# A change to a kernel

A Trainium2 kernel in raw Bass. Each change is traced through the code before it is run; then its result is given, and at the end why.

## The inputs

From the reference program:

~~~python
D_MODEL = 1024
BATCH = 1
SEQ = 256
DEPTH = 2
N_META = 16
N_A_LAYERS = DEPTH // 2
N_B_LAYERS = DEPTH - N_A_LAYERS
POOL_WINDOWS = (2, 4, 8, 16)
N_POOL_GROUPS = len(POOL_WINDOWS)
POOL_GROUP_DIM = D_MODEL // N_POOL_GROUPS
HEAD_DIM = 64
N_Q_HEADS = D_MODEL // HEAD_DIM
N_KV_HEADS = max(1, N_Q_HEADS // 8)
GROUP = N_Q_HEADS // N_KV_HEADS
ATTN_DIM = N_Q_HEADS * HEAD_DIM
KV_DIM = N_KV_HEADS * HEAD_DIM
WINDOW = 128
BLOCK = 128
N_BUCKETS = 32
MAX_DISTANCE = 128
D_FF = (((8 * D_MODEL + 2) // 3 + 255) // 256) * 256
EPS = 1e-6
PAD_FRONT = (-N_META) % BLOCK
DEPTH_2 = 1
CHUNK = 64
P_DIM = 256
SB_HEAD_DIM = 64
SB_WIDTH = 3 * D_MODEL // 8
SB_HEADS = SB_WIDTH // SB_HEAD_DIM
SB_QBLOCK = 128
ML_HEADS = 4
ML_WIDTH = 3 * D_MODEL // 8
ML_HEAD_DIM = ML_WIDTH // ML_HEADS
CONV_K = 4
SGU_WIDTH = D_MODEL - SB_WIDTH - ML_WIDTH
SGU_GROUPS = 4
SGU_GROUP_DIM = SGU_WIDTH // SGU_GROUPS
SGU_BLOCK = 128
N_GROUPS = 4
EXPERTS_PER_GROUP = 8
TOP_K = 2
MOE_BLOCK = 512
def setup_inputs(seed=0):
    out = dict(first_inputs(seed))
    for name, value in second_inputs(seed + 1).items():
        if name != "x":
            out[name + "_2"] = value
    return out
def setup_inputs(seed=0):
    import zlib
    import numpy as np
    out = dict(_drawn_inputs(seed))
    spreads = {}
    factors = {'b_k': 8.0,
     'b_q': 3.921,
     'sinks': 8.0,
     'conv_b_2': 8.0,
     'igate_b_2': 64.0,
     'mnorm_g_2': 5.521,
     'sb_out_g_2': 3.532,
     'sgu_ln_g_2': 4.418,
     'sgu_ln_b_2': 21.963,
     'sgu_b_2': 5.511,
     'sgu_out_g_2': 4.475,
     'norm2_g_2': 2.727,
     'router_gb_2': 5.296,
     'router_eb_2': 8.0,
     'ple_norm_g_2': 64.0}
    for name, (base, spread) in spreads.items():
        noise = np.random.default_rng([zlib.crc32(name.encode()), seed]).standard_normal(out[name].shape)
        drawn = base * np.exp(spread * noise) if base else spread * noise
        out[name] = __import__('jax').numpy.asarray(drawn.astype(out[name].dtype))
    for name, factor in factors.items():
        out[name] = (out[name] * factor).astype(out[name].dtype)
    return out
~~~

## The kernel

This version passes the check below. Parts that the changes do not touch are left out, as marked.

~~~python
import numpy as np
import concourse.bass as bass
from concourse import mybir
from contextlib import ExitStack
F32 = mybir.dt.float32
F32R = mybir.dt.float32r
BF16 = mybir.dt.bfloat16
I32 = mybir.dt.int32
ACT = mybir.ActivationFunctionType
ALU = mybir.AluOpType
AX = mybir.AxisListType
P = 128
D = 1024
KD = D // P
N_META = 16
SEQ = 256
T = N_META + SEQ
NB = SEQ // P
# ... lines 19 to 23 left out
HD = 64
HEADS_PER_GROUP = 4
EPS = 1e-6
NEG = -1e30
SB_H = 6
SB_W = SB_H * HD
SB_C = SB_W // P
ML_H = 4
ML_D = 96
# ... lines 33 to 38 left out
FEW = 64
# ... lines 40 to 52 left out
FIRST = {}
_t = 0
for _name, _n, _ in STREAM:
    FIRST[_name] = _t
    _t += _n
SPLIT = [(_name, _p) for _name, _n, _ in STREAM if _name != "w_pool" for _p in range(2 * _n)]
SPLIT.insert(SPLIT.index(("w_q", 2)), ("w_kv", 0))
NUMBER = {_piece: _i for _i, _piece in enumerate(SPLIT)}
FIRST_PIECE = {_name: NUMBER[_name, 0] for _name, _ in SPLIT}
TRANSFERS = {"w_q": 4, "w_o": 4}
MORE, _more = {}, [0] * SLOTS
for _name, _n, _ in STREAM:
# ... lines 65 to 70 left out
NORMS = [("mixpre0", 8), ("mixpost0", 8), ("ffnpre0", 8), ("ffnpost0", 8), ("pre1", 8),
         ("mixpost1", 8), ("ffnpre1", 8), ("ffnpost1", 8), ("norm1", 8), ("sb_out", SB_C),
         ("norm2", 8), ("ple", 8), ("final", 8)]
NORM, SQ0 = {}, {}
_s = 0
for _i, (_name, _n) in enumerate(NORMS):
    NORM[_name], SQ0[_name] = _i, _s
    _s += _n
SUMMED = {"mixpost0": 4, "ffnpre0": 6, "ffnpost0": 7, "pre1": 6, "mixpost1": 7, "ffnpre1": 6, "ffnpost1": 7,
# ... lines 80 to 118 left out
def bass_two_blocks(nc, a, out):
    bias_rows = nc.dram_tensor("bias_rows", (NH, 3 * P), F32, kind="Internal").ap()
    ctx = ExitStack()
    with ctx:
# ... lines 123 to 125 left out
        def sem(name):
            if name not in sems:
                sems[name] = ctx.enter_context(nc.semaphore(name))
            return sems[name]
# ... lines 130 to 145 left out
        hs = sb("hs", [P, KD, T])
        mix = sb("mix", [P, KD, T])
# ... lines 148 to 156 left out
        ones = sb("ones", [P, P])
# ... lines 158 to 162 left out
        with ExitStack() as turn:
            xh = sb("xh", [P, 9, SEQ], F32R, turn)
            xl = sb("xl", [P, 9, SEQ], F32R, turn)
# ... lines 166 to 191 left out
        ps = ctx.enter_context(nc.psum_tensor("ps", [P, 8, 512], F32))
# ... lines 193 to 228 left out
        ob = take(ML_H, SEQ)
# ... lines 230 to 232 left out
        e1 = take(2, 3 * P)
        sp = take(2, 3 * P)
        aw = take(2, 3 * P)
        yaT = take(SB_C, SEQ)
        yb = take(ML_H, SEQ)
# ... lines 238 to 259 left out
        def V(name, i=0, rows=P):
            return vec[0:rows, VCOL[name] + i:VCOL[name] + i + 1]
        def R(name, n, at=0):
# ... lines 263 to 268 left out
        def ring_steps(eng, name, body, first=0, last=None):
# ... lines 270 to 302 left out
        def wait_hs(eng, k, c):
            eng.wait_ge(hs_add(c), k * (KD // 2) + c // 2 + 1)
# ... lines 305 to 319 left out
        def split_buffer(name, i, j):
            p = i * 2 + j if type(i) is int else 4 + j
            k = BUFFER[name, p]
            if k >= 2:
                high, low = third if k == 2 else fourth
                return high[:, :], low[:, :]
            return wh[:, k, :], wl[:, k, :]
# ... lines 327 to 354 left out
        def _(sp_):
            sp_.dma_start(hs[:, :, :], a["hT"]).then_inc(sem("hs_loaded"), 16)
# ... lines 357 to 429 left out
            sp_.wait_ge(sem("y_split"), 9)
            sp_.dma_start(wproj, a["w_proj"].rearrange("a p n -> p (a n)")).then_inc(sem("proj_loaded"), 16)
            for slot, i in ((0, 1), (1, 2), (2, 2), (3, 3)):
                done, count = tile_done("w_out", i)
                sp_.wait_ge(sem(done), count)
                experts(slot // CHUNKS, slot % CHUNKS)
            sp_.wait_ge(sem("wout_psum"), KD)
# ... lines 437 to 441 left out
            for i, count in ((0, (TEAMS - 2) * CHUNKS + 1), (1, (TEAMS - 1) * CHUNKS)):
                sp_.wait_ge(sem("chunk_used"), count)
                slot, _ = tile_at(FIRST["w_ple"] + i)
                sp_.dma_start(ring[:, slot, 0:4096], a["w_ple"][i:i + 1, :, :].rearrange("a p n -> p (a n)"))\
                   .then_inc(sem(f"tile_ready{slot}"), 16)
            for c in range(KD):
                sp_.wait_ge(sem("out_ready"), c + 1)
                sp_.dma_start(out[:, c, :], mix[:, c, 0:SEQ]).then_inc(sem("out_stored"), 16)
# ... lines 450 to 469 left out
        def residual_add(eng, k, cols, c):
            n = cols.stop - cols.start
            eng.wait_ge(sem("delta_ready"), k * KD + c + 1)
            eng.tensor_tensor(hs[:, c, cols], hs[:, c, cols], mix[:, c, 0:n], ALU.add).then_inc(hs_add(c), 1)
# ... lines 474 to 523 left out
        def _(pool):
            chain = Chain(pool, "pool_chain")
            pool.memset(ones[:, :], 1.0).then_inc(sem("ones_ready"), 1)
# ... lines 527 to 531 left out
            first = 2 * P
# ... lines 533 to 555 left out
            for s in range(2):
                pool.memset(zpre[s][0:ML_D, :, 0:3], 0.0).then_inc(sem("zpre_padded"), 1)
# ... lines 558 to 568 left out
            pool.wait_ge(sem("y_split"), 9)
# ... lines 570 to 579 left out
        def r_of(name):
            return rstd[:, NORM[name] % 2, :]
        def square(act, name, c, src, n, rows=P, **kw):
# ... lines 583 to 589 left out
            act.activation(square_at(name, c)[0:rows, 0:n], src, ACT.Square, **kw).then_inc(sem("sq_ready"), 1)
        def rsqrt(act, chain, name, width, n):
            r = r_of(name)[:, 0:n]
            act.wait_ge(sem("sq_used"), SQ0[name] + dict(NORMS)[name])
            chain(act.activation(r, ps[:, 6, 0:n], ACT.Ln, scale=1.0 / width, bias=EPS))
            act.activation(r, r, ACT.Exp, scale=-0.5).then_inc(sem("r_ready"), 1)
# ... lines 596 to 601 left out
        def split_hi(act, name, slot, rnd, i, j, size):
# ... lines 603 to 605 left out
            high, _ = split_buffer(name, i, j)
            for to, src in parts_of(name, high, ring[:, slot, j * size:(j + 1) * size], size):
                ins = act.activation(to, src, ACT.Copy)
            ins.then_inc(sem("hi_done"), 1)
        def split_lo(dve, name, slot, rnd, i, j, size):
            piece = NUMBER[name, i * 2 + j] if type(i) is int else i * 2 + (FIRST_PIECE[name] + j)
            dve.wait_ge(sem("hi_done"), piece + 1)
            high, low = split_buffer(name, i, j)
            w = ring[:, slot, j * size:(j + 1) * size]
            for (to, src), (h, _) in zip(parts_of(name, low, w, size), parts_of(name, high, w, size)):
                ins = dve.tensor_tensor(to, src, h.bitcast(F32), ALU.subtract)
            ins.then_inc(sem("lo_done"), 1)
        def kv_hi(act):
            act.wait_ge(sem("kv_loaded"), 6 * 16)
            buffer_free(act, "w_kv", 0, 0)
            act.activation(split_buffer("w_kv", 0, 0)[0], wkv, ACT.Copy).then_inc(sem("hi_done"), 1)
        def kv_lo(dve):
            dve.wait_ge(sem("hi_done"), NUMBER["w_kv", 0] + 1)
# ... lines 624 to 629 stand in the diff
            slot, rnd = tile_at(FIRST[name] + i)
            return [(slot, rnd, i, j, size) for j in range(2)]
        HEAD_PAIRS = NH // 2
        def keys_of(t):
            return (0, N_META + P) if t < 2 else (N_META, 2 * P)
        BY_HEAD = (0, 2, 1, 3)
        def score_bank(t):
            return ps[:, t % 2, t // 2 * SEQ:(t // 2 + 1) * SEQ]
        def weights_of(u, t):
            return lg[u % 4 // 2][:, u % 2 * 4 + t, :]
        def wo_out(act, c):
            act.wait_ge(sem("wo_psum"), c + 1)
            act.activation(mix[:, c, 0:SEQ], wo_bank(c), ACT.Identity, bias=V("b_o", c))\
               .then_inc(sem("mix_ready"), 1)
            square(act, "mixpost1", c, wo_bank(c), SEQ, bias=V("b_o", c))
        def conv_sigmoid(i):
            at = 4 + i % 2 * 2
            return mix[0:ML_D, at:at + 2, 0:SEQ]
        def sb_out_bank(c):
            return ps[:, 5 + c % 2 * 2, 0:SEQ]
        def y_chunks():
            return [(yaT[:, c, :], P) for c in range(SB_C)] + [(ycT[:, c, :], P) for c in range(NB)] \
                + [(yb[0:ML_D, h, :], ML_D) for h in range(ML_H)]
        def z_parts(parts, n):
            bank = ps[:, n % Z_BANKS, :]
            kind, i = parts
            if kind == "conv":
                return [(zpre[i // ML_H][0:ML_D, i % ML_H, 3:], bank[0:ML_D, 0:SEQ], ACT.Copy, {})]
            if kind == "ob":
                return [(ob[0:ML_D, i, :], bank[0:ML_D, 0:SEQ], ACT.Copy, {})]
            if kind == "gate":
                return [(gt[0:ML_H, i, :], bank[0:ML_H, 0:SEQ], ACT.Identity,
                         {"bias": V("fgate_b" if i else "igate_b", 0, ML_H)})]
            if kind == "qa":
                return [(qaT[:, i, :], bank[:, 0:SEQ], ACT.Copy, {"scale": HD ** -0.5})]
# ... lines 665 to 675 left out
        def ffn_act(act, chain, l, n, cols):
            gu, dn, pre, post = f"w_gu{l}", f"w_dn{l}", f"ffnpre{l}", f"ffnpost{l}"
            x = xhT if l == 0 else xh
            for c in range(KD):
                wait_hs(act, 2 * l, c)
                act.activation(x[:, c, 0:n], hs[:, c, cols], ACT.Copy, scale=V(pre, c)).then_inc(sem("xh_ready"), 1)
# ... lines 682 to 685 left out
            def silu(f, j):
                act.wait_ge(sem("gr_ready"), f + (l * NF + 1))
                act.activation(mix[:, 2 + j, 0:n], mix[:, j, 0:n], ACT.Silu).then_inc(sem("silu_ready"), 1)
# ... lines 689 to 700 left out
            def leave(c):
                act.wait_ge(sem("dn_psum"), 2 * (l * KD + c) + 2)
                act.activation(mix[:, c, 0:n], ps[:, 4 + c % 2, 0:n], ACT.Copy).then_inc(sem("mix_ready"), 1)
# ... lines 704 to 715 left out
        def _(act):
# ... lines 717 to 735 left out
            for c in range(KD):
                wait_hs(act, 1, c)
                act.activation(xh[:, c, :], hs[:, c, N_META:], ACT.Copy, scale=V("mixpre1", c)).then_inc(sem("xh_ready"), 1)
                square(act, "pre1", c, hs[:, c, :], T)
            kv_hi(act)
            for c in range(KD):
                act.activation(xkh[:, c, :], hs[:, c, :], ACT.Copy, scale=V("kv_norm", c)).then_inc(sem("xkh_ready"), 1)
# ... lines 743 to 790 left out
            for c in range(KD):
                act.wait_ge(sem("xn_ready"), c + 1)
                act.activation(xh[:, c, :], mix[:, c, 0:SEQ], ACT.Copy).then_inc(sem("xh_ready"), 1)
            products = iter(enumerate(x for outs in Z_OUT for x in outs))
            def leave(results):
                for parts in results:
                    n, _ = next(products)
# ... lines 798 to 801 left out
            def sgu_spread():
                act.wait_ge(sem("sgu_centred"), 1)
                act.activation(mix[:, 0:2, 0:SG_W], vc, ACT.Square).then_inc(sem("sgu_sq"), 1)
                act.wait_ge(sem("sgu_var"), 1)
                chain(act.activation(small[:, 8:16], small[:, 8:16], ACT.Ln, scale=1.0 / SG_D, bias=EPS))
                act.activation(small[:, 8:16], small[:, 8:16], ACT.Exp, scale=-0.5).then_inc(sem("sgu_r"), 1)
            def sgu_norm():
# ... lines 809 to 814 left out
                act.activation(small[:, 16:18], small[:, 16:18], ACT.Exp, scale=-0.5).then_inc(sem("sgu_yr"), 1)
            def sb_step(i):
                if i < SB_H:
# ... lines 818 to 823 left out
                    act.activation(e, e, ACT.Ln, bias=1.0).then_inc(sem("sb_ln"), 1)
                if 1 <= i <= SB_H:
# ... lines 826 to 828 left out
                    act.activation(aw[:, (i - 1) % 2, :], ps[:, 3 + (i - 1) % 2, 0:3 * P], ACT.Exp).then_inc(sem("sb_exp"), 1)
                if i >= 3 and i % 2 == 1:
# ... lines 831 to 833 left out
                    square(act, "sb_out", c, sb_out_bank(c), SEQ)
            def sigmoid(v):
                chain(act.activation(v, v, ACT.Exp, scale=-1.0))
                chain(act.activation(v, v, ACT.Ln, bias=1.0))
                return act.activation(v, v, ACT.Exp, scale=-1.0)
            for piece in range(14):
                leave(Z_OUT[piece][:-2])
                if piece < 12:
                    split_hi(act, "w_z", *halves("w_z", piece // 2 + 1, PIECE)[piece % 2])
                leave(Z_OUT[piece][-2:])
                if piece == 1:
                    act.preload_act_table_set("natural_log_exp_and_others")
                if piece == 3:
                    sgu_spread()
                if piece == 6:
                    sgu_norm()
                if piece == 9:
                    act.wait_ge(sem("yc_psum"), 1)
                    act.activation(ycT.rearrange("p a b -> p (a b)"), ps[:, 7, :], ACT.Copy).then_inc(sem("yc_ready"), 1)
                if piece >= SB_FIRST:
                    sb_step(piece - SB_FIRST)
                if piece == 8:
                    chain(act.activation(gt[0:ML_H, 2, :], gt[0:ML_H, 1, :], ACT.Abs))
                    chain(act.activation(gt[0:ML_H, 2, :], gt[0:ML_H, 2, :], ACT.Exp, scale=-1.0))
                    act.activation(gt[0:ML_H, 2, :], gt[0:ML_H, 2, :], ACT.Ln, bias=1.0).then_inc(sem("gate_ln"), 1)
                if piece == 10:
                    act.wait_ge(sem("gate_m"), 1)
                    act.activation(gt[0:ML_H, 6, :], gt[0:ML_H, 6, :], ACT.Exp, scale=-1.0).then_inc(sem("em_ready"), 1)
                if piece >= 10:
                    i = piece - 10
                    act.wait_ge(sem("conv_bounded"), i + 1)
                    sigmoid(conv_sigmoid(i)).then_inc(sem("conv_sig"), 1)
            rsqrt(act, chain, "sb_out", SB_W, SEQ)
            act.wait_ge(sem("ob_bounded"), 1)
# ... lines 868 to 878 stand in the diff
                if h >= 2:
                    act.wait_ge(sem("ml_num"), h - 1)
                for b, cols in ((0, slice(0, SEQ)), (1, slice(SEQ, 3 * P))):
                    act.activation(aw[:, h % 2, cols], sp[:, h % 2, cols], ACT.Exp, scale=-1.0,
# ... lines 883 to 889 stand in the diff
                if SB_C <= j < SB_C + NB:
                    act.wait_ge(sem("yc_ready"), 1)
                else:
                    act.wait_ge(sem("y_fin"), j + 1 if j < SB_C else j + 1 - NB)
                act.activation(xh[0:rows, j, :], src, ACT.Copy).then_inc(sem("yh_ready"), 1)
            ml_decay(0)
            ml_floor(0)
            ml_decay(1)
            ml_floor(1)
# ... lines 899 to 911 stand in the diff
                ml_square(h)
                y_high(SB_C + NB + h - 2)
                ml_rsqrt(h)
            for h in (2, 3):
                y_high(SB_C + NB + h)
            for i in range(1, 4):
                for x in halves("w_out", i, 9 * P):
                    split_hi(act, "w_out", *x)
            for c in range(KD):
                wait_hs(act, 4, c)
                square(act, "norm2", c, hs[:, c, N_META:], SEQ)
# ... lines 923 to 935 left out
            def gathered(n):
                act.wait_ge(sem("gathered"), 2 * n + 1)
                first = n % 2 * 4
                act.activation(xb[n // 2 % 2][:, first:first + 2, :].rearrange("p a n -> p (a n)"), ps[:, 5, :], ACT.Copy)\
                   .then_inc(sem("xb_ready"), 1)
            def extra(b):
                count = busiest(act, b)
                with act.If(count > FEW):
                    with act.Fori(0, ROUNDS - 1) as r:
                        over = Over(act, r, b)
                        over.wait("pe", "low gathered")
# ... lines 947 to 978 left out
            for c in range(KD):
                wait_hs(act, 5, c)
                act.activation(xh[:, c, :], hs[:, c, N_META:], ACT.Copy, scale=V("ple", c)).then_inc(sem("xh_ready"), 1)
# ... lines 982 to 986 left out
            for c in range(KD):
                act.wait_ge(sem("ple_scaled"), c + 1)
                act.activation(mix[:, c, 0:SEQ], mix[:, c, 0:SEQ], ACT.Sigmoid).then_inc(sem("ple_sig"), 1)
# ... lines 990 to 1002 left out
        def stay_busy(pe, bank, n):
            weights, moving = cst[:, 0:P // 2].bitcast(BF16), cst[:, 0:SEQ].bitcast(BF16)
            for _ in range(n):
                pe.matmul(ps[:, bank, :], weights, moving, start=True, stop=True)
        def ffn_pe(pe, mm3, sum_squares, l, n):
# ... lines 1008 to 1010 left out
            def piece(i, j):
                f = i * 2 + j
                pe.wait_ge(sem("lo_done"), f + (base + 1))
# ... lines 1014 to 1036 left out
            pe.wait_ge(sem("lo_done"), base + 2)
# ... lines 1038 to 1051 left out
            for c in range(KD):
                if c >= 2:
                    pe.wait_ge(sem("sq_ready"), SQ0[post] + c - 1)
                for j in range(2):
                    pe.wait_ge(sem("lo_done"), base + 2 * c + j + 1)
# ... lines 1057 to 1069 left out
        def _(pe):
            mm = pe.matmul
            def sum_squares(name, c, n, rows=P):
                k, last, summed = SQ0[name] + c, dict(NORMS)[name] - 1, SUMMED.get(name, 0)
                if c < summed - 1:
                    return
                first = c == max(summed - 1, 0)
                if first and NORM[name]:
                    pe.wait_ge(sem("r_ready"), NORM[name])
# ... lines 1079 to 1085 left out
                mm(ps[:, 6, 0:n], ones[0:rows, :], src, start=first, stop=(c == last)).then_inc(sem("sq_used"), summed if c < summed else 1)
            def mm3(o, w, x, first, last, swap=False):
                (wh_, wl_), (xh_, xl_) = w, x
                for n, (p, q) in enumerate(((wh_, xh_), (wl_, xh_), (wh_, xl_))):
                    if swap:
                        p, q = q, p
                    ins = mm(o, p, q, start=first and n == 0, stop=last and n == 2)
                return ins
# ... lines 1094 to 1098 left out
            mm(ps[0:NH, 7, 0:P], relb[:, :], C("buckets", rows=32), start=True, stop=True).then_inc(sem("brow_psum"), 1)
# ... lines 1100 to 1118 left out
            pe.wait_ge(sem("lo_done"), FIRST_PIECE["w_q"] + 2)
# ... lines 1120 to 1133 left out
            pe.wait_ge(sem("lo_done"), NUMBER["w_kv", 0] + 1)
# ... lines 1135 to 1140 left out
            def query(c):
                pe.wait_ge(sem("lo_done"), NUMBER["w_q", c // 2] + 1)
# ... lines 1143 to 1152 left out
            def scores(u):
                if u >= 4:
                    pe.wait_ge(sem("q_ready"), u + 1)
                for j in range(2):
                    rows = slice(j * HD, j * HD + HD)
                    if u:
                        pe.wait_ge(sem("lg_ready"), 4 * (u - 1) + 2 * j + 2)
                    for t in (j, 2 + j):
                        first, n = keys_of(t)
# ... lines 1162 to 1186 left out
            def project(c, k):
                if k == 0:
                    pe.wait_ge(sem("lo_done"), NUMBER["w_o", c // 2] + 1)
                pe.wait_ge(sem("o_ready"), k + 1)
                first = (k % 2 * 4 + k // 2) * 256 + c % 2 * P
# ... lines 1192 to 1250 left out
            def sb_scores(h):
                rows = slice(h % 2 * HD, h % 2 * HD + HD)
                pe.wait_ge(sem("z_evac"), z_done("ka", SB_C - 1))
# ... lines 1254 to 1266 left out
            def sb_values(h):
# ... lines 1268 to 1271 left out
                if h == 4:
                    pe.wait_ge(sem("sq_ready"), SQ0["sb_out"] + 1)
# ... lines 1274 to 1279 left out
            for i, outs in enumerate(Z_OUT):
                piece = FIRST_PIECE["w_z"] + i
                pe.wait_ge(sem("lo_done"), piece + 1)
                high, low = split_buffer("w_z", i // 2, i % 2)
                for q, (kind, b) in enumerate(outs):
# ... lines 1285 to 1287 left out
                    for k in range(KD):
                        pe.wait_ge(sem("x_ready"), 3 * KD + k + 1)
                        if kind in Z_TOKENS:
                            at = slice(k * 256, k * 256 + 256)
                            t = slice(b * P, b * P + P)
                            ins = mm3(bank[:, 0:256], (high[:, at], low[:, at]),
                                      (xh[:, k, t], xl[:, k, t]), k == 0, k == KD - 1, swap=True)
                        else:
                            first, m = z_cols(outs, q)
                            at = slice(k * 256 + first, k * 256 + first + m)
                            ins = mm3(bank[0:m, 0:SEQ], (high[:, at], low[:, at]),
                                      (xh[:, k, 0:SEQ], xl[:, k, 0:SEQ]), k == 0, k == KD - 1)
# ... lines 1300 to 1312 left out
            for c in range(SB_C):
                sum_squares("sb_out", c, SEQ)
            pe.wait_ge(sem("gate_g"), 1)
            pe.wait_ge(sem("sb_exp"), SB_H)
            for b in range(NB):
                ins = pe.transpose(ps[:, 3, b * ML_H:(b + 1) * ML_H], gt[0:ML_H, 3, b * P:(b + 1) * P], C("ident", ML_H, ML_H))
            ins.then_inc(sem("gcol_psum"), 1)
            pe.wait_ge(sem("em_ready"), 1)
            def ml_scores(h):
                if h >= 2:
                    pe.wait_ge(sem("ml_max"), 2 * h - 2)
                    pe.wait_ge(sem("ml_em"), h - 1)
                mm(ps[:, 4 + h % 2, :], ident[0:ML_H, h:h + 1].to_broadcast([ML_H, P]),
                   gt[0:ML_H, 5:7, :].rearrange("p a t -> p (a t)"), start=True, stop=True).then_inc(sem("ml_bc"), 1)
                if h == 0:
                    pe.wait_ge(sem("z_evac"), Z_COUNT)
                    pe.wait_ge(sem("cv_ready"), ML_H)
                if h >= 2:
                    pe.wait_ge(sem("ml_w"), h - 1)
                q, k, s = cv[0:ML_D, h, :], cv[0:ML_D, ML_H + h, :], ps[:, h % 2, :]
                mm(s[:, 0:SEQ], k[:, 0:P], q, start=True, stop=True)
                mm(s[:, SEQ:3 * P], k[:, P:SEQ], q[:, P:SEQ], start=True, stop=True).then_inc(sem("ml_s"), 1)
            def ml_values(h):
                pe.wait_ge(sem("ml_w"), h + 1)
                if h == 0:
# ... lines 1338 to 1344 stand in the diff
                    mm(o[:, at + P:at + SEQ], lhs0, w[:, P:SEQ], start=True, stop=False)
                    ins = mm(o[:, at + P:at + SEQ], lhs1, w[:, SEQ:3 * P], start=False, stop=True)
# ... lines 1347 to 1379 stand in the diff
            for b in range(NB):
                for k in range(KD):
                    pe.wait_ge(sem("xn_ready"), KD + k + 1)
                    ins = mm(ps[:, 0, b * 36:(b + 1) * 36], mix[:, k, b * P:(b + 1) * P], rw[:, k, :],
                             start=(k == 0), stop=(k == KD - 1))
            ins.then_inc(sem("router_psum"), 1)
            for b in range(NB):
                for c in range(KD):
                    q = b * 2 + c // 4
                    ins = pe.transpose(ps[:, 1 + q, c % 4 * P:c % 4 * P + P], mix[:, c, b * P:(b + 1) * P], ident)
# ... lines 1390 to 1403 left out
            mm(ps[:, 5, NE:2 * NE], ones[:, :], oh(2)[:, 0, :], start=True, stop=False)
            mm(ps[:, 5, NE:2 * NE], C("strict"), oh(2)[:, 1, :], start=False, stop=True)
            mm(ps[:, 5, 2 * NE:3 * NE], ones[:, :], oh(2)[:, 0, :], start=True, stop=False)
            mm(ps[:, 5, 2 * NE:3 * NE], ones[:, :], oh(2)[:, 1, :], start=False, stop=True).then_inc(sem("rank_psum"), 1)
            def pick(out, c, select):
                at = slice(c * P, (c + 1) * P)
# ... lines 1410 to 1427 left out
            def gate_up(b, c, x):
                for i in range(KD // GU_CHUNKS):
                    k = c * (KD // GU_CHUNKS) + i
                    for j in range(TEAM):
                        rows = slice(j * FEW, (j + 1) * FEW)
# ... lines 1433 to 1439 left out
            def down(b):
                for k in range(2):
                    for i in range(2):
                        for j in range(TEAM):
                            rows = slice(j * FEW, (j + 1) * FEW)
# ... lines 1445 to 1535 left out
            pe.wait_ge(sem("lo_done"), FIRST_PIECE["w_ple"] + 1)
            pe.wait_ge(sem("hi_done"), FIRST_PIECE["w_ple"] + 2)
# ... lines 1538 to 1546 left out
            for c in range(4):
                if c == 2:
                    pe.wait_ge(sem("lo_done"), FIRST_PIECE["w_ple"] + 2)
                for k in range(KD):
                    pe.wait_ge(sem("x_ready"), 4 * KD + k + 1)
                    high, low = ple_weights(c, k)
# ... lines 1553 to 1556 left out
            for c in range(4, KD):
                pe.wait_ge(sem("lo_done"), FIRST_PIECE["w_ple"] + c // 2 + 1)
# ... lines 1559 to 1567 left out
        def post_apply(dve, k, norm, cols):
            n = cols.stop - cols.start
            dve.wait_ge(sem("r_ready"), NORM[norm] + 1)
            for c in range(KD):
                dve.wait_ge(sem("mix_ready"), k * KD + c + 1)
                normed(dve, mix[:, c, 0:n], mix[:, c, 0:n], norm, c, r_of(norm)[:, 0:n]).then_inc(sem("delta_ready"), 1)
                residual_add(dve, k, cols, c)
        def x_low(dve, u, c, full, high, low):
            dve.wait_ge(sem("xh_ready"), u * KD + c + 1)
            dve.tensor_tensor(low, full, high.bitcast(F32), ALU.subtract).then_inc(sem("x_ready"), 1)
        def ffn_dve(dve, l, n, cols):
# ... lines 1579 to 1586 left out
            dve.wait_ge(sem("r_ready"), NORM[pre] + 1)
            def gate(f, j):
                dve.wait_ge(sem("gu_psum"), f + (l * NF + 1))
                dve.tensor_tensor(mix[:, j, 0:n], ps[:, 2 * j, 0:n], r, ALU.mult).then_inc(sem("gr_ready"), 1)
            def up(j):
                dve.tensor_tensor(mix[:, 4 + j, 0:n], ps[:, 2 * j + 1, 0:n], r, ALU.mult).then_inc(sem("up_ready"), 1)
# ... lines 1593 to 1709 left out
        def _(dve):
            chain = Chain(dve, "dve_chain")
            dve.wait_ge(sem("consts_loaded"), 32)
            for j in range(2):
                rows = slice(j * HD, (j + 1) * HD)
# ... lines 1715 to 1717 left out
            dve.wait_ge(sem("r_ready"), 1)
            for c in range(KD):
                normed(dve, hp[:, c, PADT:], hs[:, c, :], "mixpre0", c, r_of("mixpre0")).then_inc(sem("h_ready"), 1)
# ... lines 1721 to 1734 left out
            dve.wait_ge(sem("r_ready"), NORM["pre1"] + 1)
# ... lines 1736 to 1749 left out
            def by_token():
                dve.wait_ge(sem("kv_psum"), 3)
                b_v = R("b_v", P)
                dve.tensor_tensor(vtok[0:N_META, 0, :], ps[0:N_META, 7, 0:P], b_v[0:N_META, :], ALU.add).then_inc(sem("v_ready"), 1)
# ... lines 1754 to 1763 left out
            def logits(u):
# ... lines 1765 to 1768 left out
                for t in BY_HEAD:
                    n, first = keys_of(t)[1], P - N_META if t < 2 else 0
# ... lines 1771 to 1784 left out
            def shares(u):
                k = 4 * u
                dve.wait_ge(sem("exp_ready"), 5 * (u + 1))
                den = small[:, 96 + k:100 + k]
                chain(dve.tensor_tensor(den, den, small[:, 64 + k:68 + k], ALU.add))
                chain(dve.reciprocal(den, den))
                for t in BY_HEAD:
                    v = weights_of(u, t)[:, 0:keys_of(t)[1]]
                    dve.tensor_scalar(v, v, den[:, t:t + 1], None, ALU.mult).then_inc(sem("p_ready"), 1)
# ... lines 1794 to 1820 left out
            for x in halves("w_z", 0, PIECE):
                split_lo(dve, "w_z", *x)
            def norm_input(name):
                dve.wait_ge(sem("r_ready"), NORM[name] + 1)
                for c in range(KD):
                    normed(dve, mix[:, c, 0:SEQ], hs[:, c, N_META:], name, c, r_of(name)[:, 0:SEQ])\
                        .then_inc(sem("xn_ready"), 1)
            norm_input("norm1")
            for c in range(KD):
                x_low(dve, 3, c, mix[:, c, 0:SEQ], xh[:, c, :], xl[:, c, :])
            groups = vc.rearrange("p b (g c) -> p (b g) c", c=SG_D)
            NG = NB * SG
            g4 = [gt[0:ML_H, i, :] for i in range(7)]
# ... lines 1834 to 1838 left out
            def sgu_variance():
                dve.wait_ge(sem("sgu_sq"), 1)
                dve.tensor_reduce(small[:, 8:8 + NG].rearrange("p (b g) -> p b g", g=SG),
                                  mix[:, 0:2, 0:SG_W].rearrange("p b (g c) -> p b g c", c=SG_D), AX.X, ALU.add)\
# ... lines 1843 to 1850 left out
            def sgu_gated():
                dve.wait_ge(sem("sgu_psum"), 1)
                for g in range(SG):
                    u = uc[:, :, g * SG_D:(g + 1) * SG_D]
                    dve.scalar_tensor_tensor(u, ps[:, 7, g * P:(g + 1) * P].rearrange("p (b c) -> p b c", b=NB), V("sgu_b", g), u,
                                             ALU.add, ALU.mult).then_inc(sem("sgu_y"), 1)
            def sgu_scaled():
                dve.wait_ge(sem("sgu_yr"), 1)
                for b in range(NB):
                    dve.scalar_tensor_tensor(uc[:, b, :], uc[:, b, :], small[:, 16 + b:17 + b], R("sgu_out", SG_W),
                                             ALU.mult, ALU.mult).then_inc(sem("sgu_out"), 1)
            def ml_gates():
                dve.wait_ge(sem("gate_ln"), 1)
                chain(dve.tensor_scalar(g4[1], g4[1], 0.0, None, ALU.min))
                chain(dve.tensor_tensor_scan(g4[4], g4[1], g4[2], 0.0, ALU.add, ALU.subtract))
# ... lines 1866 to 1872 stand in the diff
                    dve.wait_ge(sem("sb_E"), i - 1)
                s = sp[:, i % 2, :]
                chain(dve.scalar_tensor_tensor(s, ps[:, 3 + i % 2, 0:3 * P], 0.0, e1[:, i % 2, :], ALU.max, ALU.add))
                diag = s.rearrange("p (a b) -> p a b", a=3)[:, 0:3:2, :]
                dve.tensor_tensor(diag, diag, C("strict").unsqueeze(1).to_broadcast([P, 2, P]), ALU.mult)\
                   .then_inc(sem("sb_sp"), 1)
            def conv_silu(i):
                j = 2 * i
                dve.wait_ge(sem("conv_sig"), i + 1)
                dve.tensor_tensor(cv[0:ML_D, j:j + 2, :], cv[0:ML_D, j:j + 2, :], conv_sigmoid(i), ALU.mult)\
# ... lines 1883 to 1885 left out
            for piece in range(2, 18):
                if piece < 14:
                    split_lo(dve, "w_z", *halves("w_z", piece // 2, PIECE)[piece % 2])
                for work_ in behind.get(piece, []):
                    work_()
                if 0 <= piece - 2 - SB_FIRST < SB_H:
                    sb_softplus(piece - 2 - SB_FIRST)
                if 13 <= piece < 13 + ML_H:
                    conv_silu(piece - 13)
                if 11 <= piece < 11 + ML_H:
                    for j in range(2 * (piece - 11), 2 * (piece - 11) + 2):
                        conv(dve, chain, j, "conv_done")
                    i = piece - 11
# ... lines 1899 to 1901 left out
                    dve.tensor_scalar(conv_sigmoid(i), cv[0:ML_D, 2 * i:2 * i + 2, :], -80.0, None, ALU.max)\
                       .then_inc(sem("conv_bounded"), 1)
            dve.wait_ge(sem("z_evac"), Z_COUNT)
            dve.tensor_scalar(ob[0:ML_D, :, :], ob[0:ML_D, :, :], -80.0, None, ALU.max).then_inc(sem("ob_bounded"), 1)
            dve.wait_ge(sem("gcol_psum"), 1)
            dve.tensor_copy(small[:, 20:20 + NB * ML_H], ps[:, 3, 0:NB * ML_H]).then_inc(sem("gcol_ready"), 1)
            dve.wait_ge(sem("gcol_ready"), 1)
            def ml_maxima(h):
# ... lines 1910 to 1912 left out
                for b, cols in ((0, slice(0, SEQ)), (1, slice(SEQ, 3 * P))):
                    at = 20 + ML_H * b + h
                    dve.tensor_scalar(sp[:, h % 2, cols], ps[:, 4 + h % 2, b * P:SEQ], small[:, at:at + 1], None, ALU.max)\
                       .then_inc(sem("ml_max"), 1)
            def ml_weights(h):
                dve.wait_ge(sem("ml_s"), h + 1)
                dve.wait_ge(sem("ml_d"), h + 1)
# ... lines 1920 to 1940 stand in the diff
            for c in range(SB_C):
                normed(dve, yaT[:, c, :], yaT[:, c, :], "sb_out", c, r_of("sb_out")[:, 0:SEQ]).then_inc(sem("y_fin"), 1)
            def y_low(j):
                src, rows = y_chunks()[j]
                dve.wait_ge(sem("yh_ready"), j + 1)
                dve.tensor_tensor(xl[0:rows, j, :], src, xh[0:rows, j, :].bitcast(F32), ALU.subtract)\
                   .then_inc(sem("y_split"), 1)
            ml_maxima(1)
# ... lines 1949 to 1967 stand in the diff
            for h in (2, 3):
                y_low(SB_C + NB + h)
            for c in range(KD):
# ... lines 1971 to 1977 stand in the diff
            def gathered(n):
                dve.wait_ge(sem("gathered"), 2 * n + 2)
                first = n % 2 * 4 + 2
                dve.tensor_copy(xb[n // 2 % 2][:, first:first + 2, :].rearrange("p a n -> p (a n)"), ps[:, 6, :])\
                   .then_inc(sem("xb_ready_d"), 1)
            def extra(b):
                count = busiest(dve, b)
                with dve.If(count > FEW):
                    with dve.Fori(0, ROUNDS - 1) as r:
# ... lines 1987 to 1993 left out
                        over.wait("pe", "high gathered")
# ... lines 1995 to 2053 left out
            dve.wait_ge(sem("r_ready"), NORM["ple"] + 1)
            dve.wait_ge(sem("pp_ready"), KD)
            def gate_add(c):
                dve.wait_ge(sem("ple_sig"), c + 1)
                chain(dve.tensor_tensor(mix[:, c, 0:SEQ], mix[:, c, 0:SEQ], ppT[:, c, :], ALU.mult))
                dve.tensor_tensor(hs[:, c, N_META:], hs[:, c, N_META:], mix[:, c, 0:SEQ], ALU.add).then_inc(hs_add(c), 1)
# ... lines 2060 to 2068 left out
            dve.wait_ge(sem("r_ready"), NORM["final"] + 1)
# ... lines 2070 to 2087 left out
def kernel(**inputs):
# ... lines 2089 to 2098 left out
    def put(name, v, rows=P):
# ... lines 2100 to 2133 left out
        at = CCOL["invcnt"] + g * PADT
# ... lines 2135 to 2154 left out
    at, part = 0, {}
# ... lines 2156 to 2162 left out
    ob = part["ob"]
# ... lines 2164 to 2191 left out
~~~

## The check

Each version is built for the chip and then run in the instruction-level simulator with its race detector on. The run must end, and the outputs must be finite and agree with the reference within bounds. A version can fail by a data race, a semaphore race, a deadlock, NaN or inf, wrong values, a read of memory that it has not written, or a refusal by the build. The simulator fills memory that was never written with NaN and refuses most reads of bytes that still belong to an earlier tile.

## Change 1, to the kernel above

~~~diff
--- before.py
+++ after.py
@@ -624,6 +624,11 @@
             high, low = split_buffer("w_kv", 0, 0)
             dve.tensor_tensor(low, wkv, high.bitcast(F32), ALU.subtract).then_inc(sem("lo_done"), 1)
         PLE_BANK = (4, 5, 7, 0, 1, 2, 3, 4)
+        WOUT_BANK = (4, 5, 0, 1)
+        def ml_out(h):
+            return ps[0:ML_D, 3 + 4 * (h % 2), :]
+        def ml_sum(h):
+            return ps[0:ML_D, 2, h % 2 * SEQ:(h % 2 + 1) * SEQ]
         def wo_bank(c):
             return ps[:, (c + 2) % 4, 0:SEQ]
         def halves(name, i, size):
@@ -868,11 +873,11 @@
             sigmoid(ob[0:ML_D, :, :]).then_inc(sem("ob_ready"), 1)
             r4 = mix[0:ML_D, ML_H:2 * ML_H, 0:SEQ]
             def ml_square(h):
-                act.wait_ge(sem("ml_h"), h + 1)
-                act.activation(mix[0:ML_D, h, 0:SEQ], yb[0:ML_D, h, :], ACT.Square).then_inc(sem("ml_sq"), 1)
+                act.wait_ge(sem("ml_num"), h + 1)
+                act.activation(mix[0:ML_D, h, 0:SEQ], ml_out(h)[:, 0:SEQ], ACT.Square).then_inc(sem("ml_sq"), 1)
             def ml_rsqrt(h):
                 act.wait_ge(sem("ml_ss"), h + 1)
-                chain(act.activation(r4[:, h, :], ps[0:ML_D, 2, 0:SEQ], ACT.Ln, scale=1.0 / ML_D, bias=EPS))
+                chain(act.activation(r4[:, h, :], ml_sum(h), ACT.Ln, scale=1.0 / ML_D))
                 act.activation(r4[:, h, :], r4[:, h, :], ACT.Exp, scale=-0.5).then_inc(sem("ml_r"), 1)
             def ml_decay(h):
                 act.wait_ge(sem("ml_max"), 2 * h + 2)
@@ -883,7 +888,7 @@
                                    bias=small[:, 20 + ML_H * b + h:21 + ML_H * b + h]).then_inc(sem("ml_exp"), 1)
             def ml_floor(h):
                 if h >= 2:
-                    act.wait_ge(sem("ml_h"), h - 1)
+                    act.wait_ge(sem("ml_ss"), h - 1)
                 act.activation(e1[0:ML_D, h % 2, 0:SEQ], ps[0:ML_D, 4 + h % 2, SEQ:2 * SEQ], ACT.Copy).then_inc(sem("ml_em"), 1)
             def y_high(j):
                 src, rows = y_chunks()[j]
@@ -899,13 +904,13 @@
             for x in halves("w_out", 0, 9 * P):
                 split_hi(act, "w_out", *x)
             ml_decay(2)
+            ml_square(0)
             for j in range(SB_C + NB):
                 y_high(j)
-            ml_square(0)
+            ml_decay(3)
+            ml_square(1)
             ml_floor(2)
-            ml_decay(3)
             ml_rsqrt(0)
-            ml_square(1)
             ml_floor(3)
             ml_rsqrt(1)
             for h in (2, 3):
@@ -1338,7 +1343,8 @@
                     pe.wait_ge(sem("gcol_ready"), 1)
                 if h >= 2:
                     pe.wait_ge(sem("ml_h"), h - 1)
-                w, o = aw[:, h % 2, :], ps[0:ML_D, 3 + 4 * (h % 2), :]
+                    pe.wait_ge(sem("ml_sq"), h - 1)
+                w, o = aw[:, h % 2, :], ml_out(h)
                 v = slice(h * ML_D, (h + 1) * ML_D)
                 for lhs0, lhs1, at in ((vb[:, 0, v], vb[:, 1, v], 0), (ones[:, 0:ML_D], ones[:, 0:ML_D], SEQ)):
                     mm(o[:, at:at + P], lhs0, w[:, 0:P], start=True, stop=True)
@@ -1347,33 +1353,44 @@
                 ins.then_inc(sem("ml_num"), 1)
             def ml_squares(h):
                 pe.wait_ge(sem("ml_sq"), h + 1)
-                if h:
-                    pe.wait_ge(sem("ml_r"), h)
-                mm(ps[0:ML_D, 2, 0:SEQ], ones[0:ML_D, 0:ML_D], mix[0:ML_D, h, 0:SEQ], start=True, stop=True)\
-                    .then_inc(sem("ml_ss"), 1)
+                pe.wait_ge(sem("ml_h"), h + 1)
+                if h >= 2:
+                    pe.wait_ge(sem("ml_r"), h - 1)
+                mm(ml_sum(h), ones[0:ML_D, 0:ML_D], mix[0:ML_D, h, 0:SEQ], start=True, stop=False)
+                mm(ml_sum(h), ones[0:ML_D, 0:ML_D], e1[0:ML_D, h % 2, 0:SEQ], start=False, stop=True).then_inc(sem("ml_ss"), 1)
+            def wout(c, first, last):
+                pe.wait_ge(sem("lo_done"), FIRST_PIECE["w_out"] + c + 1)
+                high, low = split_buffer("w_out", c // 2, c % 2)
+                if first == 0 and c >= 4:
+                    wait_hs(pe, 4, c - 4)
+                for k, (_, rows) in enumerate(y_chunks()):
+                    if not first <= k < last:
+                        continue
+                    pe.wait_ge(sem("y_split"), k + 1)
+                    at = slice(k * P, (k + 1) * P)
+                    ins = mm3(ps[:, WOUT_BANK[c % 4], 0:SEQ], (high[0:rows, at], low[0:rows, at]),
+                              (xh[0:rows, k, :], xl[0:rows, k, :]), k == 0, k == 8)
+                if last == 9:
+                    ins.then_inc(sem("wout_psum"), 1)
+            stay_busy(pe, 7, 6)
             ml_scores(0)
+            stay_busy(pe, 7, 4)
             ml_scores(1)
+            stay_busy(pe, 7, 4)
             ml_values(0)
             ml_scores(2)
             ml_values(1)
             ml_scores(3)
-            for h in range(2, ML_H):
-                ml_squares(h - 2)
-                ml_values(h)
-            for h in range(2, ML_H):
+            ml_squares(0)
+            ml_values(2)
+            ml_squares(1)
+            ml_values(3)
+            for h in (2, 3):
+                pe.wait_ge(sem("ml_em"), h + 1)
+                wout(h - 2, 0, SB_C + NB)
                 ml_squares(h)
             for c in range(KD):
-                piece = FIRST_PIECE["w_out"] + c
-                pe.wait_ge(sem("lo_done"), piece + 1)
-                high, low = split_buffer("w_out", c // 2, c % 2)
-                if c >= 4:
-                    wait_hs(pe, 4, c - 4)
-                for k, (_, rows) in enumerate(y_chunks()):
-                    pe.wait_ge(sem("y_split"), k + 1)
-                    at = slice(k * P, (k + 1) * P)
-                    ins = mm3(ps[:, c % 4, 0:SEQ], (high[0:rows, at], low[0:rows, at]),
-                              (xh[0:rows, k, :], xl[0:rows, k, :]), k == 0, k == 8)
-                ins.then_inc(sem("wout_psum"), 1)
+                wout(c, SB_C + NB if c < 2 else 0, 9)
             for c in range(KD):
                 sum_squares("norm2", c, SEQ)
             stay_busy(pe, 7, 4)
@@ -1866,7 +1883,8 @@
                 dve.tensor_tensor(g4[3], g4[0], g4[4], ALU.subtract).then_inc(sem("gate_g"), 1)
                 dve.wait_ge(sem("gate_g"), 1)
                 chain(dve.tensor_tensor_scan(g4[5], g4[3], g4[3], 0.0, ALU.max, ALU.max))
-                dve.tensor_tensor(g4[6], g4[4], g4[5], ALU.add).then_inc(sem("gate_m"), 1)
+                chain(dve.tensor_tensor(g4[6], g4[4], g4[5], ALU.add))
+                dve.tensor_scalar(g4[6], g4[6], -48.0, None, ALU.max).then_inc(sem("gate_m"), 1)
             def sb_softplus(i):
                 dve.wait_ge(sem("sb_ln"), i + 1)
                 if i >= 2:
@@ -1920,21 +1938,21 @@
                 w = aw[:, h % 2, :]
                 dve.scalar_tensor_tensor(w, ps[:, h % 2, 0:3 * P], ML_D ** -0.5, w, ALU.mult, ALU.mult)\
                    .then_inc(sem("ml_w"), 1)
-            def ml_quotient(h):
+            def ml_divisor(h):
                 dve.wait_ge(sem("ml_num"), h + 1)
                 dve.wait_ge(sem("ml_em"), h + 1)
-                den = e1[0:ML_D, h % 2, 0:SEQ]
-                o = ps[0:ML_D, 3 + 4 * (h % 2), :]
+                den, o = e1[0:ML_D, h % 2, 0:SEQ], ml_out(h)
                 chain(dve.tensor_tensor(den, o[:, SEQ:2 * SEQ], den, ALU.max))
                 chain(dve.scalar_tensor_tensor(den, o[:, SEQ:2 * SEQ], -1.0, den, ALU.mult, ALU.max))
-                chain(dve.reciprocal(den, den))
-                dve.tensor_tensor(yb[0:ML_D, h, :], o[:, 0:SEQ], den, ALU.mult).then_inc(sem("ml_h"), 1)
+                if h == 0:
+                    dve.wait_ge(sem("ob_ready"), 1)
+                dve.scalar_tensor_tensor(yb[0:ML_D, h, :], o[:, 0:SEQ], V("mnorm", h, ML_D), ob[0:ML_D, h, :], ALU.mult, ALU.mult)
+                dve.scalar_tensor_tensor(den, den, EPS, den, ALU.mult, ALU.mult).then_inc(sem("ml_h"), 1)
             def ml_output(h):
                 dve.wait_ge(sem("ml_r"), h + 1)
-                dve.wait_ge(sem("ob_ready"), 1)
+                dve.wait_ge(sem("ml_h"), h + 1)
                 y = yb[0:ML_D, h, :]
-                chain(dve.scalar_tensor_tensor(y, y, V("mnorm", h, ML_D), mix[0:ML_D, ML_H + h, 0:SEQ], ALU.mult, ALU.mult))
-                dve.tensor_tensor(y, y, ob[0:ML_D, h, :], ALU.mult).then_inc(sem("y_fin"), 1)
+                dve.tensor_tensor(y, y, mix[0:ML_D, ML_H + h, 0:SEQ], ALU.mult).then_inc(sem("y_fin"), 1)
             ml_maxima(0)
             dve.wait_ge(sem("r_ready"), NORM["sb_out"] + 1)
             dve.wait_ge(sem("ya_ready"), SB_C)
@@ -1949,19 +1967,21 @@
             ml_weights(0)
             ml_weights(1)
             ml_maxima(2)
-            ml_quotient(0)
+            ml_divisor(0)
             ml_maxima(3)
             ml_weights(2)
-            ml_quotient(1)
-            ml_output(0)
+            ml_divisor(1)
+            for x in halves("w_out", 0, 9 * P)[0:1]:
+                split_lo(dve, "w_out", *x)
             ml_weights(3)
-            for x in halves("w_out", 0, 9 * P):
+            for x in halves("w_out", 0, 9 * P)[1:2]:
                 split_lo(dve, "w_out", *x)
-            ml_quotient(2)
-            ml_output(1)
-            ml_quotient(3)
             for j in range(SB_C + NB):
                 y_low(j)
+            ml_divisor(2)
+            ml_output(0)
+            ml_output(1)
+            ml_divisor(3)
             for h in (2, 3):
                 y_low(SB_C + NB + h - 2)
                 ml_output(h)
@@ -1971,7 +1991,7 @@
                 if c + 2 < KD:
                     split_lo(dve, "w_out", *halves("w_out", (c + 2) // 2, 9 * P)[c % 2])
                 dve.wait_ge(sem("wout_psum"), c + 1)
-                dve.tensor_tensor(hs[:, c, N_META:], hs[:, c, N_META:], ps[:, c % 4, 0:SEQ], ALU.add)\
+                dve.tensor_tensor(hs[:, c, N_META:], hs[:, c, N_META:], ps[:, WOUT_BANK[c % 4], 0:SEQ], ALU.add)\
                    .then_inc(hs_add(c), 1)
             norm_input("norm2")
             routing(dve, chain)
~~~

### Trace

1. Hunks in order.
- Names: `WOUT_BANK = (4, 5, 0, 1)`; `ml_out(h)` is bank 3 (even h) or 7 (odd h); `ml_sum(h)` is bank 2, column half h % 2.
- ACT `ml_square` waits `ml_num` and reads `ml_out(h)[:, 0:SEQ]`; `ml_rsqrt` reads `ml_sum(h)`, with no bias.
- ACT `ml_floor` waits `ml_ss` in place of `ml_h`.
- ACT order: decay(2), square(0), y_high 0..4, decay(3), square(1), floor(2), rsqrt(0), floor(3), rsqrt(1).
- PE `ml_values` gains `ml_sq >= h-1`.
- PE `ml_squares`: two matmuls, the second reading `e1`; `wout` split into parts; three `stay_busy(pe, 7, ·)`; new order.
- DVE `ml_gates` clamps `g4[6]` at -48.
- DVE `ml_divisor` replaces `ml_quotient`; `ml_output` is shortened.
- DVE order changes.
- The residual add reads `WOUT_BANK[c % 4]`.

2. Readers of `ml_out(h)`. Before the change only DVE read this bank. Now ACT reads it too:
`act.wait_ge(sem("ml_num"), h + 1)`, then `act.activation(mix[0:ML_D, h, 0:SEQ], ml_out(h)[:, 0:SEQ], ACT.Square)`.
DVE `ml_divisor(h)` waits `ml_num >= h+1` and `ml_em >= h+1`, then reads `o[:, SEQ:2 * SEQ]` twice and (behind `ob_ready` for h = 0) `o[:, 0:SEQ]` once. A bank is 512 fp32, so both column halves lie in one bank, partitions 0..95. Does anything order the two readers?

3. h = 0, bank 3. ACT runs `ml_decay(2)`, whose wait is `ml_max >= 6`, then `ml_square(0)` with `ml_num >= 1`. DVE raises `ml_max` to 6 in `ml_maxima(2)` and goes at once to `ml_divisor(0)`. That waits `ml_num >= 1`, `ml_em >= 1` (from `ml_floor(0)`, earlier on ACT than the square) and `ob_ready`, also earlier. ACT has no wait on `ml_h`, and DVE has none on `ml_sq`. So three DVE reads of bank 3 run beside two short Exp activations and the Square read of bank 3. The Trainium skill, "PSUM — Partial Sum Buffer", states that two engines on one bank and quadrant at once collide, a ScalarE read against a VectorE read included, even on disjoint columns. The pair is unordered, and both engines are released by the same DVE increment.

4. Other heads. h = 1, bank 7: `ml_square(1)` follows `y_high(0..4)` and `ml_decay(3)`. The last DVE increment ACT has seen is `ml_max >= 8` from `ml_maxima(3)`, which precedes `ml_divisor(1)`. `ml_divisor(1)` needs `ml_em >= 2` from `ml_floor(1)`, before the square. Unordered again. h = 2, bank 3: `ml_divisor(2)` needs `ml_em >= 3`, `ml_floor(2)`, earlier than `ml_square(2)`; ACT waits only `ml_num >= 3`. Unordered. h = 3, bank 7: `ml_square(3)` follows `y_high(5)`, which waits `y_fin >= 4` from `ml_output(0)`; `ml_divisor(3)` comes after that increment. All four heads carry the pair.

5. Bank 2, now in two halves. PE writes `ml_sum(1)` (columns 256..511) after `ml_sq >= 2` and `ml_h >= 2`; the old `ml_r >= h` wait now holds only for h >= 2, as `h - 1`. ACT reads `ml_sum(0)` in `ml_rsqrt(0)`, which stands after `ml_square(1)` and `ml_floor(2)`. PE's `ml_squares(1)` follows `ml_values(2)`, whose waits are `ml_w >= 3`, `ml_h >= 1`, `ml_sq >= 1`. None comes after `ml_rsqrt(0)`, so a PE write and an ACT read of bank 2 can overlap. For h = 2: `ml_r >= 1` covers `ml_rsqrt(0)`, and `ml_sq >= 3` comes from `ml_square(2)`, issued after `ml_rsqrt(1)`, whose Ln is chained, so that read has finished. For h = 3 `ml_square(3)` follows `ml_rsqrt(2)` likewise. Only h = 1 stays open: a second bank conflict, later than step 3.

6. `stay_busy(pe, 7, 6)` writes all of bank 7. Among the earlier readers of bank 7: `sb_out_bank(1)` is bank 5 + 2 = 7, squared by ACT; PE's `sum_squares("sb_out", c, SEQ)` consumes those squares. The `ycT` copy at piece 9 precedes the `em_ready` activation at piece 10 on ACT, and PE waits `em_ready`. The copy of `sb_out_bank` into `yaT` behind `ya_ready` and the `Z_BANKS` value are in lines left out. This place is undecided.

7. `e1` as divisor. `ml_floor(h)` writes it, DVE rewrites it as `EPS * den * den` and raises `ml_h`, PE reads it after `ml_h >= h+1`. `ml_floor(2)` waits `ml_ss >= 1`, raised on the matmul that reads `e1[:, 0]`, and that matmul followed `ml_h >= 1`. The reuse is closed. Inside `ml_divisor` the `yb` write carries no increment; `ml_h` sits on the next DVE instruction, and `ml_output` waits for it. The last instruction reads `den`, whose writer is chained.

8. Early `wout` into banks 4 and 5. `wout(0, 0, 5)` follows `ml_em >= 3`, ACT's last read of bank 4. DVE's `ml_maxima(2)` read is covered by `ml_w >= 4` in `ml_values(3)`. Bank 5 is covered by `ml_em >= 4` and the same `ml_w`. The group starts at k == 0 and resumes at k = 5; the matmuls between target banks 5 and 2, so the bits of bank 4 survive. c = 2, 3 use banks 0, 1, last read by `ml_weights(2)`, `(3)`. c = 4..7 wait `wait_hs(pe, 4, c - 4)`. `wout_psum` still counts 8.

9. Deadlock. DVE's `y_low(0..4)` needs ACT's `y_high(0..4)`, which follows `ml_square(0)` and needs `ml_num >= 1` and `y_fin` 1..3, all earlier. `ml_decay(3)` needs `ml_max >= 8` and `ml_num >= 2`; `ml_values(1)` needs `ml_w >= 2`. `ml_maxima(3)` needs `ml_scores(3)`, waiting `ml_max >= 4`, `ml_em >= 2`. `ml_weights(3)` needs decay(3), which does not depend on it. `ml_floor(2)` needs `ml_squares(0)`: `ml_sq >= 1`, `ml_h >= 1`. `ml_divisor(2)` gets `ml_em >= 3` and `ml_num >= 3`. `ml_floor(3)` needs `ml_ss >= 2`, available after `ml_divisor(1)`. `wout(0, 0, 5)` needs `y_split >= 5` and `lo_done`, both raised before `ml_divisor(2)`. No cycle appears.

10. Values. With y = num/den, rsqrt(mean(y²) + EPS)·y equals num·rsqrt(mean(num²) + EPS·den²). The second matmul sums 96 equal rows of `EPS·den²`, and `scale=1.0 / ML_D` restores one copy. The clamp bounds the floor at e^48 ≈ 7e20; EPS·den·den ≈ 5e35, times 96 ≈ 5e37, below the fp32 limit of 3.4e38. The algebra holds.

11. Weighing. The ACT and DVE reads of bank 3 (step 3) are unordered on every schedule and recur for each head; the bank 2 write against the read (step 5) comes second. Bank 7 under `stay_busy` is undecided and would be the same kind of fault. The remaining doubt is whether the detector flags only accesses that overlap in time. The forecast is a data race, as a PSUM bank conflict at `ml_square(0)` against `ml_divisor(0)`.

Verdict before the run: it fails with a data race (chance of passing: 17 in 100).

### Result

The version failed with a data race.

~~~text
PsumBankConflict: PSUM bank conflict (core 0): Activation READ(ps) and the earlier DVE READ(ps) both use PSUM bank 3, partitions 0-31, and nothing orders them: the earlier instruction is DVE instruction #577 and engine Activation is only synchronized with DVE instructions through #576.
Prior Instruction I-11340 : DVE TensorTensor wait:S[ml_em]>=1 out=[dt.float32@work_set+7168:[[11968, 96], [1, 256]]] in=[dt.float32@ps_set+1792:[[4096, 96], [1, 256]], dt.float32@work_set+7168:[[11968, 96], [1, 256]]] op=AluOpType.max  update:S[dve_chain]++1
Current Instruction I-1640 : ACT Activation wait:S[ml_num]>=1 out=[dt.float32@mix_set:[[2176, 96], [1, 256]]] in=[dt.float32@ps_set+1536:[[4096, 96], [1, 256]], 0, 1, 0] func=ActivationFunctionType.Square  update:S[ml_sq]++1
~~~

## Trying a fix

Step 3 found it: in bank 3, ACT `ml_square(0)` I-1640 waits only `ml_num`; DVE max I-11340 is #577, ACT synchronized through #576. Step 4's heads match. `ml_square` must wait for the divisor's `ml_h`; step 5's bank 2 needs `ml_r >= h` again.

~~~diff
--- before.py
+++ after.py
@@ -875,4 +875,5 @@
             def ml_square(h):
                 act.wait_ge(sem("ml_num"), h + 1)
+                act.wait_ge(sem("ml_h"), h + 1)
                 act.activation(mix[0:ML_D, h, 0:SEQ], ml_out(h)[:, 0:SEQ], ACT.Square).then_inc(sem("ml_sq"), 1)
             def ml_rsqrt(h):
@@ -1355,6 +1356,6 @@
                 pe.wait_ge(sem("ml_sq"), h + 1)
                 pe.wait_ge(sem("ml_h"), h + 1)
-                if h >= 2:
-                    pe.wait_ge(sem("ml_r"), h - 1)
+                if h:
+                    pe.wait_ge(sem("ml_r"), h)
                 mm(ml_sum(h), ones[0:ML_D, 0:ML_D], mix[0:ML_D, h, 0:SEQ], start=True, stop=False)
                 mm(ml_sum(h), ones[0:ML_D, 0:ML_D], e1[0:ML_D, h % 2, 0:SEQ], start=False, stop=True).then_inc(sem("ml_ss"), 1)
~~~

`ml_h` is raised after the divisor's last bank read, so each Square follows it. Every divisor needs only floors and outputs that ACT supplies before that Square, and `ml_rsqrt(h - 1)` needs only the earlier `ml_squares(h - 1)`; no cycle appears. The new waits could only deadlock, which the orders exclude. Bank 7 under the first `stay_busy` rests on left-out lines, so a hidden conflict there is the main doubt. A pass is forecast. Chance of passing: 84 in 100.

The patched version passed the check.

The run confirms both waits together; neither was tested alone, and the patched version was not run on a chip. The patch cures the fault. It gives up the Square beside the divisor and `ml_squares(1)` beside `ml_rsqrt(0)`. The forecast's "needs only floors and outputs" is false: every divisor also waits `ml_num` from PE. "needs only the earlier `ml_squares(h - 1)`" omits ACT's order: `ml_rsqrt(0)` follows `ml_square(1)`.

## Why change 1 failed

The deciding rule comes from the Trainium skill, "PSUM — Partial Sum Buffer": two engines that access one bank and quadrant at once collide, even with two reads of disjoint columns. The check reports such a pair when nothing orders it. On a chip an overlap raises `PSUM_COLLISION` and can return wrong data (not run).

Before the change the Square read `yb` in SBUF behind `ml_h`, so DVE was the only reader of what `ml_values(h)` wrote.

The trace in hindsight. One sentence of step 2 is too wide: ACT already read bank 7 in the `ycT` copy and bank 3 in `sb_step`, so DVE was the only reader of the `ml_values(h)` result, not of the bank. Step 3 decided the case, with two slips. `ml_decay(2)` also waits `ml_num >= 1`. The DVE increment of `ml_max` releases only ACT; DVE goes on in its own program order, and `ml_square(0)` and `ml_divisor(0)` both wait `ml_num` from PE. The message settles the doubt of step 11: the detector reports a pair that "nothing orders". Step 6 rested on left-out lines; the patch does not touch `stay_busy(pe, 7, ·)` and the simulator accepts the patched version, so its detector found no unordered pair on bank 7; the lines that order those accesses are not all printed. The failing run reached neither the bank 2 conflict of step 5 nor the pairs for h = 1 to 3 in step 4; the patched version orders them all.

To carry over. When a change gives a PSUM bank a second engine, reading or writing, or packs two results into the column halves of one bank, check that each pair of accesses by different engines to that bank and quadrant is ordered. A shared wait on the producer does not order two readers.
